# A change to a kernel

A Trainium2 kernel in raw Bass. Each change is traced through the code before it is run; then its result is given, and at the end why.

## The inputs

From the reference program:

~~~python
D_MODEL = 1024
BATCH = 1
SEQ = 256
DEPTH = 1
CHUNK = 64
Q_BLOCK = 128
D_A = D_MODEL // 2
N_A = 64
H_A = D_A // N_A
LORA_W = max(32, int(round(1.8 * D_A ** 0.5 / 32)) * 32)
LORA_A = max(32, int(round(1.8 * D_A ** 0.5 / 32)) * 32)
LORA_G = max(32, int(round(0.6 * D_A ** 0.8 / 32)) * 32)
LNX_EPS = 64e-5
D_B = D_MODEL // 2
HD_B = 64
H_B = D_B // HD_B
D_FF = ((8 * D_MODEL // 3 + 255) // 256) * 256
RMS_EPS = 1e-6
SHIFT_COLS = 3 * D_A + LORA_W + LORA_A + LORA_G
FOX_COLS = 3 * D_B + H_B
IN_COLS = SHIFT_COLS + FOX_COLS + 2 * D_MODEL
GRID_W = 64
CTX_LEN = 256
RET_HEADS = 4
RET_DK = 256
RET_DV = 512
RET_CHUNK = 128
FOURIER_GROUPS = 4
FOURIER_DG = 256
D_FF_2 = 2816
ROPE_BASE = 10000.0
EPS = 1e-6
N_MOD = 9
RET_QK = RET_HEADS * RET_DK
RET_V = RET_HEADS * RET_DV
FOURIER_W = FOURIER_GROUPS * FOURIER_DG
IN_COLS_2 = 2 * RET_QK + 2 * RET_V + FOURIER_W + 2 * D_MODEL
_drawn_inputs = setup_inputs
def setup_inputs(seed=0):
    out = dict(first_inputs(seed))
    for name, value in second_inputs(seed + 1).items():
        if name != "x":
            out[name + "_2"] = value
    return out
def setup_inputs(seed=0):
    import zlib
    import numpy as np
    out = dict(_drawn_inputs(seed))
    spreads = {}
    factors = {'rwkv_w_up': 8.0,
     'rwkv_a0': 5.093,
     'rwkv_k_k': 4.852,
     'rwkv_k_a': 3.773,
     'rwkv_lnx_g': 4.125,
     'rwkv_lnx_b': 8.0,
     'fox_q_norm': 7.586,
     'fox_k_norm': 8.0,
     'ffn2_norm': 2.987,
     'c_ctx_2': 3.62,
     'b_ada_2': 3.15,
     'norm_ffn1_2': 8.0,
     'norm_mix_2': 8.0,
     'ret_gn_w_2': 25.451,
     'norm_ffn2_2': 30.2,
     'norm_final_2': 8.094}
    for name, (base, spread) in spreads.items():
        noise = np.random.default_rng([zlib.crc32(name.encode()), seed]).standard_normal(out[name].shape)
        drawn = base * np.exp(spread * noise) if base else spread * noise
        out[name] = __import__('jax').numpy.asarray(drawn.astype(out[name].dtype))
    for name, factor in factors.items():
        out[name] = (out[name] * factor).astype(out[name].dtype)
    return out
~~~

## The kernel

This version passes the check below. Parts that the changes do not touch are left out, as marked.

~~~python
from contextlib import ExitStack
import numpy as np
import concourse.bass as bass
from concourse import mybir
F32 = mybir.dt.float32
F32R = mybir.dt.float32r
ALU = mybir.AluOpType
ACT = mybir.ActivationFunctionType
AX_X = mybir.AxisListType.X
P = 128
ROWS = 256
DM = 1024
KT = DM // P
# ... lines 14 to 20 left out
RH, RDV = 4, 512
UNIT = 2048
RING = 3
# ... lines 24 to 26 left out
PHASE = {}
def _phase(name, marks):
    PHASE[name] = len(MARKS)
# ... lines 30 to 51 left out
MARK0 = [0]
# ... lines 53 to 67 left out
NORM_H = {n: k for k, n in enumerate(("na", "nb", "nf", "nc", "ne", "ng", "nh", "ni"))}
# ... lines 69 to 77 left out
NPAR = _n
# ... lines 79 to 85 left out
def build(nc, stream, xin, params, consts, lora, bada, rope, dft, iota, out):
    with ExitStack() as ctx:
        sems = {}
        def S(name):
            if name not in sems:
                sems[name] = ctx.enter_context(nc.semaphore(name))
            return sems[name]
        def sb(name, shape, off, dt=F32):
            return nc.alloc_sbuf_tensor_at(name, shape, dt, offset=off)
# ... lines 95 to 102 left out
        A0 = CON0 + 9216
        B1, B2, C0 = HHI0 + 8192, HLO0 + 8192, XC0 + 8192
        RAW = [sb(f"RAW{i}", [P, UNIT], RAW0 + i * UNIT * 4) for i in range(RING)]
        W_HI = [sb(f"W_HI{i}", [P, UNIT], HI0 + i * UNIT * 4, F32R) for i in range(RING)]
        W_LO = [sb(f"W_LO{i}", [P, UNIT], LO0 + i * UNIT * 4, F32R) for i in range(RING)]
        H_HI = sb("H_HI", [P, 2, KT, ROWS], HHI0, F32R)
        H_LO = sb("H_LO", [P, 2, KT, ROWS], HLO0, F32R)
        XC = sb("XC", [P, 2, KT, ROWS], XC0)
        HID_HI = sb("HID_HI", [P, 2, 512], D0, F32R)
        HID_LO = sb("HID_LO", [P, 2, 512], D0 + 4096, F32R)
        SILU = sb("SILU", [P, 2, 512], D0 + 8192)
        PROD = sb("PROD", [P, 2, 512], D0 + 12288)
        NT = sb("NT", [P, KT, ROWS], D0 + 8192)
        NT2 = sb("NT2", [P, KT, ROWS], A0 + 47104)
        CON = sb("CON", [P, NCON], CON0)
        PAR = sb("PAR", [P, NPAR], CON0 + NCON * 4)
        off = (CON0 + (NCON + NPAR) * 4 + 31) // 32 * 32
        MOD = sb("MOD", [P, 72, 2], off)
        off += 576
# ... lines 122 to 127 stand in the diff
        off += 128
        LG = sb("LG", [P, 5, 8], off)
        off += 160
# ... lines 131 to 136 left out
        def par(name, i=0, n=1, rows=P):
            a = PCOLS[name][0]
            return PAR[0:rows, a + i:a + i + n]
# ... lines 140 to 193 left out
        RK = sb("RK", [P, 2, KT, ROWS], A0)
        RV = sb("RV", [P, 4, RH * RDV], A0 + 16384)
        RQ = sb("RQ", [P, KT, ROWS], A0 + 49152)
        ROPE = sb("ROPE", [P, 2, ROWS], A0 + 57344)
        RT = sb("RT", [P, 4, ROWS], A0 + 59392)
# ... lines 199 to 223 left out
        BK8 = [PS[:, i] for i in range(8)]
# ... lines 225 to 229 left out
        psum_ready = S("psum_ready")
        landed = [S(f"landed{i}") for i in range(RING)]
# ... lines 232 to 235 left out
        def split_hi(act, s, j=None, j0=0):
            if s >= NW:
                return
            u = raw(s)
            if j is None:
                act.wait_ge(landed[u % RING], 16 * (u // RING + 1))
                if s >= RING:
                    act.wait_ge(psum_ready, MARK0[s - RING + 1])
            else:
                act.wait_ge(landed[u % RING], (j - j0) * 16 + 16 * (u // RING + 1))
                act.wait_ge(psum_ready, (j - j0) * 12 + MARK0[s - RING + 1])
            nc.scalar.activation(W_HI[s % RING][:], RAW[u % RING][:], ACT.Copy).then_inc(hi_done, 1)
        def split_lo(dve, s, j=None, j0=0):
            if s >= NW:
                return
            u = raw(s)
            dve.wait_ge(hi_done, s + 1 if j is None else (j - j0) * 3 + s + 1)
            nc.vector.tensor_tensor(W_LO[s % RING][:], RAW[u % RING][:], W_HI[s % RING][:].bitcast(F32),
                                    ALU.subtract).then_inc(lo_done, 1)
        def three(acc, w_hi, w_lo, x_hi, x_lo, first, last):
            nc.tensor.matmul(acc, w_hi, x_hi, start=first, stop=False)
            nc.tensor.matmul(acc, w_hi, x_lo, start=False, stop=False)
            return nc.tensor.matmul(acc, w_lo, x_hi, start=False, stop=last)
# ... lines 259 to 265 stand in the diff
                kind, n = ORDER[u - RING]
                if kind == "w":
                    sp.wait_ge(lo_done, n + 1 if j is None else (j - j0) * 3 + n + 1)
                else:
                    sp.wait_ge(ada_used, n + 1)
            def load(u, j=None, j0=0):
# ... lines 272 to 274 left out
                sp.dma_start(RAW[u % RING][:], src).then_inc(landed[u % RING], 16)
            u = 0
            while u < NU:
# ... lines 278 to 284 left out
                    u += n // 3 * 3
                else:
                    load(u)
# ... lines 288 to 295 stand in the diff
            pool.dma_start(XC[:, 1], xin[1]).then_inc(S("ctx_in"), 16)
            pool.wait_ge(S("x_out1"), 8)
            pool.dma_start(ROPE[:], rope).then_inc(S("rope_in"), 16)
            pool.wait_ge(psum_ready, MARK0[PHASE["ret_g"]])
            pool.dma_start(IOTA[:], iota).then_inc(S("iota_in"), 16)
            pool.wait_ge(S("pv_done"), RH)
# ... lines 302 to 307 left out
        def _(pe):
            def wait_unit(s, j=None, j0=0):
                pe.wait_ge(lo_done, s + 1 if j is None else (j - j0) * 3 + s + 1)
# ... lines 311 to 315 left out
            def norm(name, tmp=NT):
                for k in range(KT):
                    norm_sum(name, k, tmp)
            def ffn(f, name, halves, h_name, then):
                n = halves * ROWS
                s0 = PHASE[name]
                rh = (lambda k: H_HI[:, 0:halves, k])
                rl = (lambda k: H_LO[:, 0:halves, k])
                def up(t, s, j=None, j0=0):
                    wait_unit(s, j, j0)
                    tt = f * FT + t
# ... lines 327 to 340 stand in the diff
                    pe.wait_ge(S("hid_lo"), a if j is None else (j - j0) * 2 + a)
                    sl = s % RING
                    for m in range(KT):
                        d = f * 88 + i * 8 + m
                        if d >= 4:
                            pe.wait_ge(S("down_added"), d - 3 if j is None else (j - j0) * 8 + d - 3)
                        for t in range(2):
                            c = (t * KT + m) * P
                            last = three(BK8[4 + m % 4][:, 0:n], W_HI[sl][:, c:c + P], W_LO[sl][:, c:c + P],
                                         HID_HI[:, t, 0:n], HID_LO[:, t, 0:n], t == 0, t == 1)
                        last.then_inc(psum_ready, 1)
                        if i == 10 and m >= 3:
                            norm_sum(then, m - 3)
                    if i == 10:
                        for k in range(5, KT):
                            norm_sum(then, k)
                up(0, s0)
                up(1, s0 + 1)
                with pe.Fori(1, 11) as j:
                    up(2, s0 + 2, j, 1)
                    down(0, s0 + 3, j, 1)
                    up(3, s0 + 4, j, 1)
                down(10, s0 + 32)
            def cols(name, banks, rhs_hi, rhs_lo, n, out_sem, kt=KT, tiles=2, first=None, behind=None):
                s0 = PHASE[name]
# ... lines 366 to 387 stand in the diff
                for q in range(n_chunks):
                    s = PHASE[name] + 2 * q
                    for half in range(2):
                        wait_unit(s + half)
                        for r, (h, r0) in enumerate(rts):
                            if half == 0 and (q * len(rts) + r) >= len(banks):
                                pe.wait_ge(S(out_sem), q * len(rts) + r - len(banks) + 1)
                            bank = BK8[banks[(q * len(rts) + r) % len(banks)]]
                            for k4 in range(4):
                                k = half * 4 + k4
                                sl = (s + half) % RING
                                c = k4 * 512
                                st, sp_ = (k == 0), (k == 7)
                                xh, xl = H_HI[:, h, k, r0:r0 + P], H_LO[:, h, k, r0:r0 + P]
# ... lines 402 to 405 left out
                            if half == 1 or r == len(rts) - 1:
                                last.then_inc(psum_ready, 1)
            ada_at = [0]
            def ada(n):
                for m in range(ada_at[0], min(ada_at[0] + n, ADA * 4)):
                    d, k, q = m // 4, m % 8, m // 8
                    u = RAW_OF[("a", d)]
                    if m == 0:
                        pe.wait_ge(S("sc_done"), 1)
                    if m % 4 == 0:
                        pe.wait_ge(landed[u % RING], 16 * (u // RING + 1))
                    z = MODR - 2 + MODR * k - 2 * q
                    last = nc.tensor.matmul(ADAP[0:MODR], SCZ[:, z:z + MODR], RAW[u % RING][:, (m % 4) * 512:(m % 4 + 1) * 512],
                                            start=(m == 0), stop=(m == ADA * 4 - 1))
                    if m % 4 == 3:
                        last.then_inc(ada_used, 1)
                ada_at[0] = min(ada_at[0] + n, ADA * 4)
            pe.wait_ge(S("con_in"), 16)
# ... lines 424 to 426 left out
            xh, xl = (lambda k: H_HI[:, 0, k]), (lambda k: H_LO[:, 0, k])
            cols("rwkv_in", [4, 5, 6, 0], xh, xl, ROWS, "pre_out", first=("norm_h", KT * NORM_H["nb"]))
            pe.wait_ge(S("pre_out"), 14)
            cols("fox_qk", [4, 5, 6, 0], xh, xl, ROWS, "fqk_out")
# ... lines 431 to 436 stand in the diff
                                        LOR[0:32, 0], start=True, stop=True)
            last.then_inc(S("lora_z"), 1)
            for i in range(IT):
# ... lines 440 to 466 left out
            pe.wait_ge(S("aa_done"), 1)
            spread(STA[:], 5, "bon")
            stat(TMP, 2, "fq")
# ... lines 470 to 476 stand in the diff
            pe.wait_ge(S("gg_done"), 1)
            for h in range(NH):
                if h >= 4 and h % 2 == 0:
# ... lines 480 to 631 left out
            cols("rwkv_proj", [0, 1, 2, 3], lambda k: YA_HI[:, k], lambda k: YA_LO[:, k], ROWS, "oa_out", kt=4, tiles=4)
            pe.wait_ge(S("yb_split"), 1)
            pe.wait_ge(S("oa_out"), 8)
# ... lines 635 to 641 stand in the diff
            norm("ne")
            ffn(2, "ffn3", 2, "ne", "ng")
            cols("ret_q", [4, 5, 6, 7], xh, xl, ROWS, "rq_out", first=("norm_h", KT * NORM_H["ng"]),
                 behind={0: lambda: norm("nh", NT2)})
            cols("ret_k", [0, 1, 2, 3], lambda k: H_HI[:, :, k], lambda k: H_LO[:, :, k], 512, "rk_out", first=("norm_h", KT * NORM_H["nh"]))
            pe.wait_ge(S("rq_out"), 8)
            pe.wait_ge(S("rk_out"), 8)
            rows("ret_v", 512, 4, [(0, 0), (0, P), (1, 0), (1, P)], [4, 5, 6, 7, 0, 1, 2, 3], "rv_out", 0)
            pe.wait_ge(S("rv_out"), 16)
            for h in range(RH + 1):
                if h < RH:
                    if h >= 1:
                        pe.wait_ge(S("pt_out"), h)
                    for kt in range(4):
                        half, k0 = kt // 2, (kt % 2) * P
# ... lines 657 to 679 left out
            pe.wait_ge(S("rn_done"), RH)
# ... lines 681 to 712 left out
            cols("out2", [4, 5, 0, 1], lambda k: M2_HI[:, k], lambda k: M2_LO[:, k], ROWS, "x_out2", first=("m2_split", 0),
                 behind={2: lambda: [norm_sum("ni", k) for k in range(3)], 3: lambda: [norm_sum("ni", k) for k in range(3, KT)]})
            ffn(3, "ffn4", 1, "ni", "nj")
# ... lines 716 to 721 stand in the diff
            def root(name):
                act.wait_ge(S("norm_ssq"), NORM[name] + 1)
                A(STD[:], NORM_BANK[name], ACT.Sqrt, scale=1.0 / DM, bias=par("epsr")).then_inc(S("norm_std"), 1)
            def round_rows(name, half, k, shift=None, tmp=NT):
                act.wait_ge(S("norm_t"), KT * NORM_H[name] + k + 1)
                if shift is None:
                    ins = A(H_HI[:, half, k], tmp[:, k], ACT.Copy)
                else:
                    ins = A(H_HI[:, half, k], tmp[:, k], ACT.Identity, bias=MOD[:, shift[0] + k, shift[1]:shift[1] + 1])
                ins.then_inc(S("norm_hi"), 1)
            def ffn(f, name, halves):
                n = halves * ROWS
                s0 = PHASE[name]
                def silu(t, mark, j=None, j0=0):
                    tt = f * FT + t
                    if tt >= 2:
                        act.wait_ge(S("hid_prod"), tt - 1 if j is None else (j - j0) * 2 + tt - 1)
                    act.wait_ge(psum_ready, mark if j is None else (j - j0) * 12 + mark)
                    A(SILU[:, t % 2, 0:n], BK8[2 * (t % 2)][:, 0:n], ACT.Silu).then_inc(S("silu"), 1)
                m0 = MARK0[s0]
                split_hi(act, s0 + 2)
                silu(0, m0 + 1)
                split_hi(act, s0 + 3)
                silu(1, m0 + 3)
                def body(j, j0, i):
                    s, m = s0 + 2 + 3 * (i - 1), m0 + 4 + 12 * (i - 1)
                    split_hi(act, s + 2, j, j0)
                    split_hi(act, s + 3, j, j0)
                    silu(2 * i, m + 1, j, j0)
                    split_hi(act, s + 4, j, j0)
                    silu(2 * i + 1, m + 11, j, j0)
                with act.Fori(1, 10) as j:
                    body(j, 1, 1)
# ... lines 755 to 771 stand in the diff
            for k in range(KT):
                round_rows("nb", 0, k)
            s0 = PHASE["rwkv_in"]
            m0 = MARK0[s0]
            for t in range(14):
                if t % 2 == 0:
                    split_hi(act, s0 + t // 2 + 2)
                act.wait_ge(psum_ready, m0 + t + 1)
# ... lines 780 to 782 left out
            for t in range(8):
                if t % 2 == 0:
                    split_hi(act, s0 + t // 2 + 2)
                act.wait_ge(psum_ready, m0 + t + 1)
# ... lines 787 to 791 left out
            for r in range(2):
                act.wait_ge(psum_ready, m0 + 2 + r)
# ... lines 794 to 808 left out
            A(STA[:], STA[:], ACT.Sqrt).then_inc(S("kk_rt"), 1)
            act.wait_ge(S("stat_sum"), STAT["fq"] + 1)
            act.wait_ge(S("stat_bc"), STAT["bon"] + 1)
            A(STA[:], BK8[2][0:NH, 0:ROWS], ACT.Sqrt, scale=1.0, bias=par("epsq", 0, 1, NH)).then_inc(S("fq_rt"), 1)
            act.wait_ge(S("stat_sum"), STAT["fk"] + 1)
            act.wait_ge(S("stat_bc"), STAT["fq"] + 1)
            A(STA[:], BK8[2][0:NH, 0:ROWS], ACT.Sqrt, scale=1.0 / 64, bias=par("epsr", 0, 1, NH)).then_inc(S("fk_rt"), 1)
            act.wait_ge(S("f_x"), 1)
            A(F3[:], F1[:], ACT.Abs).then_inc(S("f_act"), 1)
# ... lines 818 to 864 left out
            A(STA[:], BK8[2][0:NH, 0:ROWS], ACT.Sqrt, scale=1.0 / 64, bias=par("epsl", 0, 1, NH)).then_inc(S("var_rt"), 1)
            act.wait_ge(ada_used, ADA)
            A(MROW[:], ADAP[0:MODR], ACT.Copy).then_inc(S("mod_rows"), 1)
            for name, dst, banks, sem in (("rwkv_proj", OA, [0, 1, 2, 3], "oa_out"), ("fox_proj", OB, [4, 5, 6, 0], "ob_out")):
                s0 = PHASE[name]
                m0 = MARK0[s0]
                for t in range(8):
                    if t % 4 == 0:
# ... lines 873 to 878 stand in the diff
                for t in range(16):
                    if t in before:
                        before[t]()
                    if t % 2 == 0:
                        split_hi(act, s0 + t // 2 + 2)
                    if t >= 4:
# ... lines 885 to 908 stand in the diff
            for k in range(KT):
                square("ne", 0, k, "nd_x", k + 1)
            root("ne")
# ... lines 912 to 917 stand in the diff
            for k in range(2):
                square("nh", 1, k, "down_added", 256 + k + 1, NT2)
            for k in range(KT):
                round_rows("ng", 0, k, (24, 0))
                if k < 6:
                    square("nh", 1, k + 2, "down_added", 256 + k + 3, NT2)
            s0 = PHASE["ret_q"]
            split_hi(act, s0 + 2)
            root("nh")
            split_hi(act, s0 + 3)
            for k in range(KT):
                round_rows("nh", 1, k, (24, 1), NT2)
            split_hi(act, s0 + 4)
            split_hi(act, s0 + 5)
            s0 = PHASE["ret_k"]
            for h in range(RH):
                split_hi(act, s0 + h + 2)
# ... lines 935 to 940 stand in the diff
                split_hi(act, s0 + 2 * q + 3)
                for r in range(4):
                    act.wait_ge(psum_ready, MARK0[s0 + 2 * q + 1] + r + 1)
                    A(RV[:, r, 512 * q:512 * (q + 1)], BK8[[4, 5, 6, 7, 0, 1, 2, 3][(4 * q + r) % 8]], ACT.Copy).then_inc(S("rv_out"), 1)
            for h in range(RH + 1):
# ... lines 946 to 958 left out
                if h >= 1:
# ... lines 960 to 962 left out
                    A(RST[:, 0], BK8[7][:, 0:ROWS], ACT.Sqrt, scale=1.0 / RDV, bias=par("epsr")).then_inc(S("rvar_rt"), 1)
            s0 = PHASE["ret_g"]
            m0 = MARK0[s0]
            for t in range(16):
# ... lines 967 to 970 left out
                act.wait_ge(psum_ready, m0 + t + 1)
                A(SGG[:, t % 2], BK8[[4, 5, 6, 0][t % 4]][:, 0:ROWS], ACT.Silu).then_inc(S("rg_out"), 1)
            s0 = PHASE["four_in"]
            for q in range(2):
                split_hi(act, s0 + 2 * q + 2)
                split_hi(act, s0 + 2 * q + 3)
                for r in range(2):
                    act.wait_ge(psum_ready, MARK0[s0 + 2 * q + 1] + r + 1)
                    A(FX[:, r, 512 * q:512 * (q + 1)], BK8[2 * q + r], ACT.Copy).then_inc(S("fx_out"), 1)
            for q in range(8):
# ... lines 981 to 984 left out
                A(ZZ[:, (q // 2) % 2, q % 2, ROWS:512], BK8[4 + q % 2][:, ROWS:512], ACT.Copy, scale=-1.0).then_inc(S("zz_out"), 1)
            s0 = PHASE["ret_proj"]
            for t in range(8):
                split_hi(act, s0 + t + 2)
                act.wait_ge(psum_ready, MARK0[s0] + t + 1)
                A(OR[:, t], BK8[[2, 3, 6, 7][t % 4]][:, 0:ROWS], ACT.Copy).then_inc(S("or_out"), 1)
            s0 = PHASE["four_proj"]
            for t in range(8):
                if t % 2 == 0:
                    split_hi(act, s0 + t // 2 + 2)
                act.wait_ge(psum_ready, MARK0[s0] + t + 1)
                A(OF[:, t], BK8[[4, 5, 0, 1][t % 4]][:, 0:ROWS], ACT.Copy).then_inc(S("of_out"), 1)
# ... lines 997 to 1008 stand in the diff
        @block.vector
        def _(dve):
            V = nc.vector
            count = [0]
            def link(ins):
                count[0] += 1
                ins.then_inc(S("dve_link"), 1)
                dve.wait_ge(S("dve_link"), count[0])
            def scale(name, half, k, gain, dst, sem="norm_t"):
                V.scalar_tensor_tensor(out=dst[:, k], in0=XC[:, half, k], scalar=gain(k), in1=RSTD[:],
                                       op0=ALU.mult, op1=ALU.mult).then_inc(S(sem), 1)
            def rest(name, half, k, shift=None, tmp=NT):
                dve.wait_ge(S("norm_hi"), KT * NORM_H[name] + k + 1)
                hi = H_HI[:, half, k].bitcast(F32)
                if shift is None:
                    ins = V.tensor_tensor(H_LO[:, half, k], tmp[:, k], hi, ALU.subtract)
                else:
                    ins = V.scalar_tensor_tensor(out=H_LO[:, half, k], in0=tmp[:, k], scalar=MOD[:, shift[0] + k, shift[1]:shift[1] + 1],
                                                 in1=hi, op0=ALU.add, op1=ALU.subtract)
                ins.then_inc(S("norm_h"), 1)
            def reciprocal(name):
                dve.wait_ge(S("norm_std"), NORM[name] + 1)
                link(V.reciprocal(RSTD[:], STD[:]))
            def norm(name, half, gain, shift=None, tmp=NT):
                reciprocal(name)
                for k in range(KT + 2):
                    if k < KT:
                        scale(name, half, k, gain, tmp)
                    if k >= 2:
                        rest(name, half, k - 2, shift, tmp)
            def ffn(f, name, halves, gate):
# ... lines 1040 to 1042 left out
                def hidden(t, mark, dmark, j=None, j0=0):
# ... lines 1044 to 1046 left out
                    dve.wait_ge(psum_ready, x(mark, 12))
# ... lines 1048 to 1050 left out
                    if dmark is not None:
                        dve.wait_ge(psum_ready, x(dmark, 12))
# ... lines 1053 to 1056 left out
                def add(i, ms, mark, j=None, j0=0):
# ... lines 1058 to 1142 left out
            V.reciprocal(STA[:], STA[:]).then_inc(S("stat_st"), 1)
            dve.wait_ge(S("stat_bc"), STAT["kk"] + 1)
            link(V.tensor_tensor(KK[:], KK[:], pair(3), ALU.mult))
            dve.wait_ge(S("stat_sum"), STAT["bon"] + 1)
            V.tensor_copy(STA[:], BK8[2][0:NH, 0:ROWS]).then_inc(S("stat_st"), 1)
# ... lines 1148 to 1153 stand in the diff
                dve.wait_ge(S(f"{name}_rt"), 1)
                V.reciprocal(STA[:], STA[:]).then_inc(S("stat_st"), 1)
                dve.wait_ge(S("stat_bc"), STAT[name] + 1)
# ... lines 1157 to 1168 left out
            V.tensor_tensor(TMP[:], LS[:], SG[:], ALU.subtract).then_inc(S("ls_done"), 1)
            dve.wait_ge(S("f_act"), 3)
            link(V.tensor_tensor(F3[:], F3[:], F2[:], ALU.subtract))
            V.tensor_tensor_scan(STB[:], F4[:], F3[:], 0.0, ALU.mult, ALU.add).then_inc(S("lf_cum"), 1)
# ... lines 1173 to 1181 left out
            for h in range(NH + 1):
                if h < NH:
# ... lines 1184 to 1190 left out
                    V.tensor_tensor(SCO[:, h % 2, P:384], b[:, P:384], NCB[:, h], ALU.add).then_inc(S("sco_out"), 1)
# ... lines 1192 to 1224 left out
            for n in range(NC, 6 * NC):
                c = n % NC
                if n < 5 * NC:
                    dve.wait_ge(S("xz"), n - NC + 1)
                    V.tensor_tensor(XM[:, c], XM[:, c], heads(2 + n % 2), ALU.add).then_inc(S("x_out"), 1)
                dve.wait_ge(S("zx"), n - NC + 1)
                V.tensor_tensor(XT[:, c], XT[:, c], heads(4 + n % 2), ALU.add).then_inc(S("x_out"), 1)
# ... lines 1232 to 1239 left out
            for c in range(NC):
                dve.wait_ge(S("sa"), c + 1)
                for p in range(2):
                    V.tensor_tensor(AVR[0:CH, c].rearrange("p (i q v) -> p i q v", q=2, v=CH)[:, :, p],
                                    BK8[p][0:CH, 0:256].rearrange("p (i v) -> p i v", v=CH),
                                    UM[:, c].rearrange("p (i q) v -> p i q v", q=2)[:, :, p], ALU.add).then_inc(S("sa_out"), 1)
# ... lines 1246 to 1258 left out
            V.reciprocal(STA[:], STA[:]).then_inc(S("stat_st"), 1)
# ... lines 1260 to 1264 left out
            link(V.tensor_tensor(YY[:], YY[:], BO[:], ALU.add))
            link(V.tensor_tensor(YY[:], YY[:], GG[:], ALU.mult))
            link(V.tensor_copy(YA_HI[:], YY[:]))
# ... lines 1268 to 1276 stand in the diff
                                 ADAP[:, 0:4 * MODR].rearrange("p (j q n) -> p j q n", j=4, n=2), ALU.add))
            for g, (chunk, who, m) in enumerate(((1, 0, "m1"), (1, 1, "m1"), (4, 0, "m2"), (4, 1, "m2"), (7, 0, "m3"))):
                V.scalar_tensor_tensor(out=GAIN[:, g], in0=MOD[:, 8 * chunk:8 * chunk + 8, who], scalar=1.0, in1=par(m, 0, 8),
                                       op0=ALU.add, op1=ALU.mult)
            for g, (chunk, who, f) in enumerate(((2, 0, 0.5), (2, 1, 0.5), (5, 0, 1.0), (8, 0, 0.5))):
# ... lines 1282 to 1287 stand in the diff
                dve.wait_ge(S(ob_sem), 8)
                for m in range(KT):
                    split_lo(dve, s0 + m + 2)
# ... lines 1291 to 1301 left out
            def out_add(name, banks, gate, sem):
                s0 = PHASE[name]
                for m in range(KT):
                    if m % 2 == 0:
                        split_lo(dve, s0 + m // 2 + 2)
# ... lines 1307 to 1320 stand in the diff
            link(V.tensor_tensor(LG[:, 0], LG[:, 0], LG[:, 1], ALU.mult))
            link(V.tensor_tensor(LG[:, 1], LG[:, 0], LG[:, 0], ALU.mult))
            link(V.tensor_scalar(LG[:, 2], LG[:, 1], 1.0 / 17, None, ALU.mult))
# ... lines 1324 to 1326 left out
            link(V.tensor_scalar(LG[:, 1], par("dec", 0, 8), 0.0, None, ALU.min))
            link(V.scalar_tensor_tensor(out=LG[:, 4], in0=LG[:, 2], scalar=-2.0, in1=LG[:, 1], op0=ALU.mult, op1=ALU.add))
            link(V.tensor_scalar(LG[:, 3], LG[:, 4], -1.0, None, ALU.mult))
            for h in range(RH):
# ... lines 1331 to 1367 stand in the diff
                last = V.tensor_scalar(T2[:, kt], IOTA[:], par("jcol", kt), 0.0, ALU.subtract, ALU.min)
            link(last)
            def decay_arg(h):
                link(V.tensor_scalar(DD[:, 0:2], T1[:], LG[:, 4, h:h + 1], None, ALU.mult))
                V.scalar_tensor_tensor(out=DD[:, 0:2], in0=T2[:], scalar=LG[:, 3, 4 + h:5 + h], in1=DD[:, 0:2],
                                       op0=ALU.mult, op1=ALU.add).then_inc(S("d_arg"), 1)
            decay_arg(0)
            for h in range(RH + 1):
# ... lines 1376 to 1388 left out
                if h >= 1:
# ... lines 1390 to 1392 left out
                    V.scalar_tensor_tensor(out=ro, in0=BK8[6][:, 0:ROWS].unsqueeze(1).to_broadcast([P, 4, ROWS]), scalar=-1.0 / RDV,
                                           in1=ro, op0=ALU.mult, op1=ALU.add).then_inc(S("ro_c"), 1)
# ... lines 1395 to 1397 left out
                if h >= 1:
                    dve.wait_ge(S("rvar_rt"), h)
                    V.reciprocal(RST[:, 1], RST[:, 0]).then_inc(S("rn_rec"), 1)
                    dve.wait_ge(S("rn_rec"), h)
                    V.tensor_tensor(ro, ro, RST[:, 1].unsqueeze(1).to_broadcast([P, 4, ROWS]), ALU.mult).then_inc(S("rn_done"), 1)
            dve.wait_ge(S("rn_done"), RH)
            s0 = PHASE["ret_g"]
            for t in range(16):
# ... lines 1406 to 1412 left out
                V.tensor_tensor(R_LO[:, t], RO[:, t], R_HI[:, t].bitcast(F32), ALU.subtract).then_inc(S("r_split"), 1)
# ... lines 1414 to 1431 left out
def _tiles(w, kt=KT):
# ... lines 1433 to 1453 left out
def _stream(i):
# ... lines 1455 to 1458 left out
    s0 = r0 + 32 + 32 + 96
# ... lines 1460 to 1465 left out
    out += list(_units(_tiles(w["rwkv_proj"][0], 4), 4)) + list(_units(_tiles(w["fox_proj"][0], 4), 4))
# ... lines 1467 to 1483 left out
    ada = _row_units(w["w_ada_2"][0])
    assert len(out) == NW and len(ada) == ADA
    return np.ascontiguousarray(np.stack([out[n] if kind == "w" else ada[n] for kind, n in ORDER]))
def _params(i):
    w = {n: np.asarray(a) for n, a in i.items()}
    par = np.zeros((P, NPAR), np.float32)
# ... lines 1490 to 1545 left out
def _arrays(i):
    w = {n: np.asarray(i[n]) for n in ("x", "ctx_2", "rwkv_w_up", "rwkv_a_up", "rwkv_g_up")}
    xin = np.stack([w[n][0].T.reshape(KT, P, ROWS).transpose(1, 0, 2) for n in ("x", "ctx_2")])
# ... lines 1549 to 1564 left out
~~~

## The check

Each version is built for the chip and then run in the instruction-level simulator with its race detector on. The run must end, and the outputs must be finite and agree with the reference within bounds. A version can fail by a data race, a semaphore race, a deadlock, NaN or inf, wrong values, a read of memory that it has not written, or a refusal by the build. The simulator fills memory that was never written with NaN and refuses most reads of bytes that still belong to an earlier tile.

## Change 1, to the kernel above

~~~diff
--- before.py
+++ after.py
@@ -122,6 +122,8 @@
         SCZ = sb("SCZ", [P, MODR * (KT + 1) - 2], off)
         off += (MODR * (KT + 1) - 2) * 4
         off = (off + 31) // 32 * 32
+        DUM = sb("DUM", [P, 1], off)
+        off += 32
         GAIN = sb("GAIN", [P, 5, 8], off)
         off += 160
         GATE = sb("GATE", [P, 4, 8], off)
@@ -259,7 +261,10 @@
         block = ctx.enter_context(nc.Block())
         @block.sync
         def _(sp):
-            sp.dma_start(XC[:, 0], xin[0]).then_inc(S("x_in"), 16)
+            sp.dma_start(PAR[:], params).then_inc(S("par_in"), 16)
+            sp.dma_start(XC[:, 0, 0:4], xin[0, :, 0:4]).then_inc(S("x_in0"), 16)
+            sp.dma_start(XC[:, 0, 4:8], xin[0, :, 4:8]).then_inc(S("x_in1"), 16)
+            sp.dma_start(CON[:, 0:256], consts[:, 0:256]).then_inc(S("con_in"), 16)
             def free_raw(u, j=None, j0=0):
                 if u < RING:
                     return
@@ -288,8 +293,8 @@
                     u += 1
         @block.gpsimd
         def _(pool):
-            pool.dma_start(CON[:], consts).then_inc(S("con_in"), 16)
-            pool.dma_start(PAR[:], params).then_inc(S("par_in"), 16)
+            pool.wait_ge(landed[0], 16)
+            pool.dma_start(CON[:, 256:], consts[:, 256:]).then_inc(S("masks_in"), 16)
             pool.dma_start(LW[:], lora).then_inc(S("lw_in"), 16)
             pool.dma_start(MOD[:], bada).then_inc(S("bada_in"), 16)
             pool.wait_ge(psum_ready, MARK0[PHASE["fox_proj"]])
@@ -327,14 +332,15 @@
                     if tt >= 2:
                         pe.wait_ge(S("hid_prod"), tt - 1 if j is None else (j - j0) * 2 + tt - 1)
                     sl = s % RING
-                    for w in range(2):
-                        acc = BK8[2 * (t % 2) + w][:, 0:n]
-                        for k in range(KT):
-                            if t == 0 and w == 0:
-                                pe.wait_ge(S("norm_h"), KT * NORM_H[h_name] + k + 1)
-                            c = (w * KT + k) * P
-                            last = three(acc, W_HI[sl][:, c:c + P], W_LO[sl][:, c:c + P], rh(k), rl(k), k == 0, k == KT - 1)
-                        last.then_inc(psum_ready, 1)
+                    for w, k in ([(w, k) for k in range(KT) for w in range(2)] if t == 0 else
+                                 [(w, k) for w in range(2) for k in range(KT)]):
+                        if t == 0 and w == 0:
+                            pe.wait_ge(S("norm_h"), KT * NORM_H[h_name] + k + 1)
+                        c = (w * KT + k) * P
+                        last = three(BK8[2 * (t % 2) + w][:, 0:n], W_HI[sl][:, c:c + P], W_LO[sl][:, c:c + P],
+                                     rh(k), rl(k), k == 0, k == KT - 1)
+                        if k == KT - 1:
+                            last.then_inc(psum_ready, 1)
                 def down(i, s, j=None, j0=0):
                     wait_unit(s, j, j0)
                     a = f * FT + 2 * i + 2
@@ -366,22 +372,22 @@
                 units = [s for s in range(s0, NW) if s < s0 + {"rwkv_in": 7, "fox_qk": 4, "rwkv_proj": 2, "fox_proj": 2,
                          "gates": 8, "out": 4, "ret_k": 4, "ret_q": 4, "ret_g": 8, "ret_proj": 8, "four_proj": 4,
                          "gates2": 8, "out2": 4}[name]]
-                tile = 0
                 for s in units:
                     wait_unit(s)
-                    for w in range(tiles):
-                        if tile >= len(banks):
+                    turns = s == s0 and first is not None
+                    for w, k in ([(w, k) for k in range(kt) for w in range(tiles)] if turns else
+                                 [(w, k) for w in range(tiles) for k in range(kt)]):
+                        tile = (s - s0) * tiles + w
+                        if k == 0 and tile >= len(banks):
                             pe.wait_ge(S(out_sem), tile - len(banks) + 1)
-                        acc = BK8[banks[tile % len(banks)]][:, 0:n]
-                        for k in range(kt):
-                            if tile == 0 and first is not None:
-                                pe.wait_ge(S(first[0]), first[1] + k + 1)
-                            c = (w * kt + k) * P
-                            sl = s % RING
-                            last = three(acc, W_HI[sl][:, c:c + P], W_LO[sl][:, c:c + P], rhs_hi(k), rhs_lo(k),
-                                         k == 0, k == kt - 1)
-                        last.then_inc(psum_ready, 1)
-                        tile += 1
+                        if turns and w == 0:
+                            pe.wait_ge(S(first[0]), first[1] + k + 1)
+                        c = (w * kt + k) * P
+                        sl = s % RING
+                        last = three(BK8[banks[tile % len(banks)]][:, 0:n], W_HI[sl][:, c:c + P], W_LO[sl][:, c:c + P],
+                                     rhs_hi(k), rhs_lo(k), k == 0, k == kt - 1)
+                        if k == kt - 1:
+                            last.then_inc(psum_ready, 1)
                     if behind is not None and s - s0 in behind:
                         behind[s - s0]()
             def rows(name, chunk, n_chunks, rts, banks, out_sem, k0):
@@ -431,6 +437,7 @@
             rows("fox_v", DA, 1, [(0, 0), (0, P)], [1, 2], "fv_out", 0)
             pe.wait_ge(S("fqk_out"), 8)
             pe.wait_ge(S("lw_in"), 16)
+            pe.wait_ge(S("masks_in"), 16)
             pe.wait_ge(S("lora_act"), 1)
             for i in range(IT):
                 last = nc.tensor.matmul(BK8[3 + i // 2][:, (i % 2) * ROWS:(i % 2 + 1) * ROWS], LW[0:32, 0, i * P:(i + 1) * P],
@@ -470,7 +477,7 @@
             spread(STA[:], 3, "fq")
             stat(TMP, 2, "fk")
             spread(STA[:], 5, "fk")
-            ada(4)
+            ada(14)
             pe.wait_ge(S("lf_cum"), 1)
             pe.wait_ge(S("fq_norm"), 1)
             pe.wait_ge(S("fk_norm"), 1)
@@ -635,7 +642,7 @@
             cols("fox_proj", [4, 5, 6, 0], lambda k: YB_HI[:, k], lambda k: YB_LO[:, k], ROWS, "ob_out", kt=4, tiles=4)
             pe.wait_ge(S("ob_out"), 8)
             pe.wait_ge(S("mod_out"), 1)
-            cols("gates", [0, 1, 2, 3], xh, xl, ROWS, "gate_out", behind={2: lambda: norm("nf", NT2)})
+            cols("gates", [0, 1, 2, 3], xh, xl, ROWS, "gate_out", behind={0: lambda: norm("nf", NT2)})
             cols("out", [4, 5, 6, 3], lambda k: M_HI[:, k], lambda k: M_LO[:, k], ROWS, "x_out1", first=("m_split", 0),
                  behind={2: lambda: [norm_sum("nc", k) for k in range(3)], 3: lambda: [norm_sum("nc", k) for k in range(3, KT)]})
             ffn(1, "ffn2", 1, "nc", "nd")
@@ -716,6 +723,8 @@
         @block.scalar
         def _(act):
             A = nc.scalar.activation
+            def load_sqrt():
+                A(DUM[:], par("one"), ACT.Sqrt)
             def square(name, half, k, sem, v, tmp=NT):
                 act.wait_ge(S(sem), v)
                 A(tmp[:, k], XC[:, half, k], ACT.Square).then_inc(S("norm_sq"), 1)
@@ -755,17 +764,19 @@
                 body(None, 0, 10)
                 split_hi(act, s0 + 34)
             act.wait_ge(S("par_in"), 16)
+            load_sqrt()
+            for k in range(KT):
+                square("na", 0, k, f"x_in{k // 4}", 16)
+            root("na")
+            split_hi(act, 0)
+            for k in range(KT):
+                round_rows("na", 0, k)
+            split_hi(act, 1)
             act.wait_ge(S("scz_zero"), 1)
             A(SCZ[:, MODR - 2:].rearrange("p (k n) -> p k n", n=MODR)[:, :, 0:2],
               par("c", 0, 16).rearrange("p (k n) -> p k n", n=2), ACT.Silu).then_inc(S("sc_done"), 1)
-            for k in range(KT):
-                square("na", 0, k, "x_in", 16)
-            root("na")
-            split_hi(act, 0)
-            for k in range(KT):
-                round_rows("na", 0, k)
-            split_hi(act, 1)
             ffn(0, "ffn1", 1)
+            load_sqrt()
             for k in range(KT):
                 square("nb", 0, k, "down_added", 80 + k + 1)
             root("nb")
@@ -873,6 +884,9 @@
                         split_hi(act, s0 + t // 4 + 2)
                     act.wait_ge(psum_ready, m0 + t + 1)
                     A(dst[:, t], BK8[banks[t % 4]][:, 0:ROWS], ACT.Copy).then_inc(S(sem), 1)
+                    if name == "fox_proj" and t == 5:
+                        for k in range(KT):
+                            square("nf", 1, k, "ctx_in", 16, NT2)
             def gates(name, dst, banks, out_sem, used_sem, before={}):
                 s0 = PHASE[name]
                 m0 = MARK0[s0]
@@ -885,24 +899,21 @@
                         act.wait_ge(S(used_sem), (t - 4) // 2 + 1)
                     act.wait_ge(psum_ready, m0 + t + 1)
                     A(dst[:, t % 4], BK8[banks[t % 4]][:, 0:ROWS], ACT.Sigmoid).then_inc(S(out_sem), 1)
-            act.wait_ge(S("mod_out"), 1)
             gates("gates", SGA, [0, 1, 2, 3], "gate_out", "gate_used",
-                  before={1: lambda: [square("nf", 1, k, "ctx_in", 16, NT2) for k in range(KT)],
-                          7: lambda: root("nf"),
-                          10: lambda: [round_rows("nf", 1, k, (0, 1), NT2) for k in range(4)],
-                          12: lambda: [round_rows("nf", 1, k, (0, 1), NT2) for k in range(4, KT)]})
+                  before={3: lambda: root("nf"),
+                          6: lambda: [round_rows("nf", 1, k, (0, 1), NT2) for k in range(4)],
+                          8: lambda: [round_rows("nf", 1, k, (0, 1), NT2) for k in range(4, KT)]})
             for n in range(4):
                 split_hi(act, PHASE["out"] + n + 2)
                 if n == 3:
+                    load_sqrt()
                     for k in range(KT):
                         square("nc", 0, k, "x_out1", k + 1)
             root("nc")
             for k in range(KT):
                 round_rows("nc", 0, k)
             ffn(1, "ffn2", 1)
-            A(LG[:, 0], par("dec", 0, 8), ACT.Abs).then_inc(S("dec_a"), 1)
-            act.wait_ge(S("dec_a"), 1)
-            A(LG[:, 0], LG[:, 0], ACT.Exp, scale=-1.0).then_inc(S("dec_a"), 1)
+            load_sqrt()
             for k in range(KT):
                 square("nd", 0, k, "down_added", 168 + k + 1)
             root("nd")
@@ -912,6 +923,7 @@
             for k in range(KT):
                 round_rows("ne", 0, k, (0, 0))
             ffn(2, "ffn3", 2)
+            load_sqrt()
             for k in range(KT):
                 square("ng", 0, k, "down_added", 256 + k + 1)
             root("ng")
@@ -935,6 +947,9 @@
                 for w in range(2):
                     act.wait_ge(S("rk_x"), 2 * h + w + 1)
                     A(RK[:, 1, 2 * h + w], BK8[(2 * h + w) % 4][:, ROWS:512], ACT.Copy).then_inc(S("rk_out"), 1)
+            A(LG[:, 0], par("dec", 0, 8), ACT.Abs).then_inc(S("dec_a"), 1)
+            act.wait_ge(S("dec_a"), 1)
+            A(LG[:, 0], LG[:, 0], ACT.Exp, scale=-1.0).then_inc(S("dec_a"), 1)
             s0 = PHASE["ret_v"]
             for q in range(4):
                 split_hi(act, s0 + 2 * q + 2)
@@ -997,12 +1012,14 @@
             gates("gates2", SG2, [2, 3, 6, 7], "gate2_out", "gate2_used")
             for s in range(PHASE["out2"], PHASE["out2"] + 4):
                 split_hi(act, s + 2)
+            load_sqrt()
             for k in range(KT):
                 square("ni", 0, k, "x_out2", k + 1)
             root("ni")
             for k in range(KT):
                 round_rows("ni", 0, k, (48, 0))
             ffn(3, "ffn4", 1)
+            load_sqrt()
             for k in range(KT):
                 square("nj", 0, k, "down_added", 344 + k + 1)
             root("nj")
@@ -1148,6 +1165,7 @@
             dve.wait_ge(S("gg_done"), 1)
             dve.wait_ge(S("stat_bc"), STAT["bon"] + 1)
             link(V.tensor_tensor(BO[:], V_, pair(5), ALU.mult))
+            dve.wait_ge(S("masks_in"), 16)
             dve.wait_ge(S("fqk_out"), 8)
             for name, X, g in (("fq", FQ, "qn"), ("fk", FK, "kn")):
                 V.tensor_tensor(TMP[:], X[:], X[:], ALU.mult).then_inc(S("stat_in"), 1)
@@ -1268,9 +1286,8 @@
             V.tensor_tensor(YA_LO[:], YY[:], YA_HI[:].bitcast(F32), ALU.subtract).then_inc(S("ya_split"), 1)
             link(V.tensor_copy(YB_HI[:], YB[:]))
             V.tensor_tensor(YB_LO[:], YB[:], YB_HI[:].bitcast(F32), ALU.subtract).then_inc(S("yb_split"), 1)
-            for name in ("rwkv_proj", "fox_proj"):
-                for u in range(2):
-                    split_lo(dve, PHASE[name] + u + 2)
+            for u in range(2):
+                split_lo(dve, PHASE["rwkv_proj"] + u + 2)
             dve.wait_ge(S("mod_tr"), 1)
             dve.wait_ge(S("bada_in"), 16)
             link(V.tensor_tensor(MOD[:].rearrange("p (q j) n -> p j q n", j=4), MOD[:].rearrange("p (q j) n -> p j q n", j=4),
@@ -1282,6 +1299,8 @@
                 last = V.tensor_scalar(GATE[:, g], MOD[:, 8 * chunk:8 * chunk + 8, who], f, None, ALU.mult)
             last.then_inc(S("mod_out"), 1)
             dve.wait_ge(S("mod_out"), 1)
+            for u in range(2):
+                split_lo(dve, PHASE["fox_proj"] + u + 2)
             def gates(name, sg, mt, oa, ob, hi, lo, out_sem, used_sem, split_sem, oa_sem, ob_sem, behind={}):
                 s0 = PHASE[name]
                 dve.wait_ge(S(oa_sem), 8)
@@ -1307,14 +1326,55 @@
                     dve.wait_ge(psum_ready, MARK0[s0] + m + 1)
                     V.scalar_tensor_tensor(out=XC[:, 0, m], in0=BK8[banks[m % 4]][:, 0:ROWS], scalar=gate(m), in1=XC[:, 0, m],
                                            op0=ALU.mult, op1=ALU.add).then_inc(S(sem), 1)
+            def scale_nf(k0, k1):
+                for k in range(k0, k1):
+                    scale("nf", 1, k, lambda k: GAIN[:, 1, k:k + 1], NT2)
+            def rest_nf(k0, k1):
+                for k in range(k0, k1):
+                    rest("nf", 1, k, (0, 1), NT2)
             gates("gates", SGA, MT, OA, OB, M_HI, M_LO, "gate_out", "gate_used", "m_split", "oa_out", "ob_out",
-                  behind={3: lambda: [reciprocal("nf")] + [scale("nf", 1, k, lambda k: GAIN[:, 1, k:k + 1], NT2) for k in range(4)],
-                          4: lambda: [scale("nf", 1, k, lambda k: GAIN[:, 1, k:k + 1], NT2) for k in range(4, KT)],
-                          5: lambda: [rest("nf", 1, k, (0, 1), NT2) for k in range(4)],
-                          6: lambda: [rest("nf", 1, k, (0, 1), NT2) for k in range(4, KT)]})
+                  behind={1: lambda: [reciprocal("nf"), scale_nf(0, 2)], 2: lambda: scale_nf(2, 5),
+                          3: lambda: [scale_nf(5, 8), rest_nf(0, 1)], 4: lambda: rest_nf(1, 4), 5: lambda: rest_nf(4, 7),
+                          6: lambda: rest_nf(7, 8)})
             out_add("out", [4, 5, 6, 3], lambda m: 1.0, "x_out1")
             norm("nc", 0, lambda k: par("n2", k))
             ffn(1, "ffn2", 1, half_)
+            reciprocal("nd")
+            for k in range(KT):
+                scale("nd", 0, k, lambda k: par("nf", k), XC[:, 0], "nd_x")
+            norm("ne", 0, lambda k: GAIN[:, 0, k:k + 1], (0, 0))
+            ffn(2, "ffn3", 2, lambda h, m: GATE[:, h, m:m + 1])
+            norm("ng", 0, lambda k: GAIN[:, 2, k:k + 1], (24, 0))
+            split_lo(dve, PHASE["ret_q"] + 2)
+            reciprocal("nh")
+            for k in range(KT):
+                scale("nh", 1, k, lambda k: GAIN[:, 3, k:k + 1], NT2)
+            split_lo(dve, PHASE["ret_q"] + 3)
+            def rotate(ps_e, ps_o, dst, h, sem):
+                link(V.tensor_tensor(RT[:, 0], ps_e, ROPE[:, 0], ALU.mult))
+                V.tensor_tensor(RT[:, 2], ps_e, ROPE[:, 1], ALU.mult).then_inc(S(sem), 1)
+                link(V.tensor_tensor(RT[:, 1], ps_o, ROPE[:, 1], ALU.mult))
+                V.tensor_tensor(RT[:, 3], ps_o, ROPE[:, 0], ALU.mult).then_inc(S(sem), 1)
+                dve.wait_ge(S(sem), 2 * h + 2)
+                V.tensor_tensor(dst[:, 2 * h], RT[:, 0], RT[:, 1], ALU.subtract)
+                link(V.tensor_tensor(dst[:, 2 * h + 1], RT[:, 2], RT[:, 3], ALU.add))
+            dve.wait_ge(S("rope_in"), 16)
+            s0 = PHASE["ret_q"]
+            for h in range(RH):
+                if h >= 2:
+                    split_lo(dve, s0 + h + 2)
+                dve.wait_ge(psum_ready, MARK0[s0] + 2 * h + 2)
+                rotate(BK8[4 + (2 * h) % 4][:, 0:ROWS], BK8[4 + (2 * h + 1) % 4][:, 0:ROWS], RQ, h, "rq_out")
+                if h == 0:
+                    for k in range(KT):
+                        rest("nh", 1, k, (24, 1), NT2)
+            s0 = PHASE["ret_k"]
+            for h in range(RH):
+                split_lo(dve, s0 + h + 2)
+                dve.wait_ge(psum_ready, MARK0[s0] + 2 * h + 2)
+                rotate(BK8[(2 * h) % 4][:, 0:ROWS], BK8[(2 * h + 1) % 4][:, 0:ROWS], RK[:, 0], h, "rk_x")
+            for s in range(PHASE["ret_v"], PHASE["ret_v"] + 8):
+                split_lo(dve, s + 2)
             dve.wait_ge(S("dec_a"), 2)
             link(V.tensor_scalar(LG[:, 1], LG[:, 0], 2.0, None, ALU.add))
             link(V.reciprocal(LG[:, 1], LG[:, 1]))
@@ -1331,37 +1391,6 @@
                 V.tensor_scalar(LB[:, h, 0:2], par("jcol", 2, 2), LG[:, 4, h:h + 1], None, ALU.mult)
                 last = V.tensor_scalar(LB[:, h, 2:4], par("jcol", 4, 2), LG[:, 4, 4 + h:5 + h], None, ALU.mult)
             link(last)
-            reciprocal("nd")
-            for k in range(KT):
-                scale("nd", 0, k, lambda k: par("nf", k), XC[:, 0], "nd_x")
-            norm("ne", 0, lambda k: GAIN[:, 0, k:k + 1], (0, 0))
-            ffn(2, "ffn3", 2, lambda h, m: GATE[:, h, m:m + 1])
-            norm("ng", 0, lambda k: GAIN[:, 2, k:k + 1], (24, 0))
-            split_lo(dve, PHASE["ret_q"] + 2)
-            norm("nh", 1, lambda k: GAIN[:, 3, k:k + 1], (24, 1), NT2)
-            split_lo(dve, PHASE["ret_q"] + 3)
-            def rotate(ps_e, ps_o, dst, h, sem):
-                link(V.tensor_tensor(RT[:, 0], ps_e, ROPE[:, 0], ALU.mult))
-                V.tensor_tensor(RT[:, 2], ps_e, ROPE[:, 1], ALU.mult).then_inc(S(sem), 1)
-                link(V.tensor_tensor(RT[:, 1], ps_o, ROPE[:, 1], ALU.mult))
-                V.tensor_tensor(RT[:, 3], ps_o, ROPE[:, 0], ALU.mult).then_inc(S(sem), 1)
-                dve.wait_ge(S(sem), 2 * h + 2)
-                V.tensor_tensor(dst[:, 2 * h], RT[:, 0], RT[:, 1], ALU.subtract)
-                link(V.tensor_tensor(dst[:, 2 * h + 1], RT[:, 2], RT[:, 3], ALU.add))
-            dve.wait_ge(S("rope_in"), 16)
-            s0 = PHASE["ret_q"]
-            for h in range(RH):
-                if h >= 2:
-                    split_lo(dve, s0 + h + 2)
-                dve.wait_ge(psum_ready, MARK0[s0] + 2 * h + 2)
-                rotate(BK8[4 + (2 * h) % 4][:, 0:ROWS], BK8[4 + (2 * h + 1) % 4][:, 0:ROWS], RQ, h, "rq_out")
-            s0 = PHASE["ret_k"]
-            for h in range(RH):
-                split_lo(dve, s0 + h + 2)
-                dve.wait_ge(psum_ready, MARK0[s0] + 2 * h + 2)
-                rotate(BK8[(2 * h) % 4][:, 0:ROWS], BK8[(2 * h + 1) % 4][:, 0:ROWS], RK[:, 0], h, "rk_x")
-            for s in range(PHASE["ret_v"], PHASE["ret_v"] + 8):
-                split_lo(dve, s + 2)
             dve.wait_ge(S("iota_in"), 16)
             for kt in range(2):
                 V.tensor_scalar(T1[:, kt], IOTA[:], par("jcol", kt), 0.0, ALU.subtract, ALU.max)
~~~

### Trace

1. Hunks in order.
 - `DUM` [P,1], 32 bytes, before `GAIN`.
 - sync: `PAR`, two halves of `XC[:, 0]` (`x_in0`, `x_in1`), `CON[:, 0:256]` (`con_in`).
 - pool: wait `landed[0]`, rest of `CON` (`masks_in`).
 - PE `ffn.up`: t == 0 runs k outside w, banks 0 and 1.
 - PE `cols`: the same on the first unit when `first` is given.
 - PE: wait `masks_in`; `ada(4)` becomes `ada(14)`; the `nf` norm moves behind gates unit 0.
 - ACT: `load_sqrt` added in several places; SCZ Silu moved; `nf` squares inside fox_proj at t == 5; `mod_out` wait dropped; gates `before` keys 3, 6, 8; `dec_a` pair moved after ret_k.
 - DVE: wait `masks_in`; fox_proj splits after `mod_out`; `nf` pieces at `behind` 1 to 6; `LG` block moved after the ret_v splits; `norm("nh")` opened up, with its `rest` part run after the first `rotate` of ret_q.

2. `DUM`. `load_sqrt` does `A(DUM[:], par("one"), ACT.Sqrt)`. The first call follows `act.wait_ge(S("par_in"), 16)`, so the parameters have landed. Nothing printed reads `DUM`, and only ACT writes it. Whether `one` is in `PCOLS`, and whether 32 more bytes still end below `A0 = CON0 + 9216`, sits in omitted lines. The growth is small and no total can be formed.

3. Input DMAs. Squares of `na` wait `f"x_in{k // 4}"`: k = 0..3 on `x_in0`, k = 4..7 on `x_in1`, each 16, matching the slices 0:4 and 4:8. DVE's `scale("na")` runs after `norm_std`, which ACT raises after all eight squares. `pool.wait_ge(landed[0], 16)`: can a second load confuse it? Unit 3's load waits `lo_done` 1, which needs unit 0 split after `landed[0]` reached 16, so the count 16 belongs to unit 0 alone. Which masks lie above column 256, and who else reads them, is in omitted lines; PE and DVE both gain `masks_in` waits at the start of the lora and fq parts.

4. `up` at t = 0. Pairs run (0,0), (1,0), (0,1), ..., (1,7). Accumulators are `BK8[0]` and `BK8[1]`. Could a start flag of one group clear the other? The Trainium skill's PSUM page limits the clearing to one bank, and these are two banks. The `norm_h` wait sits at w == 0, before both uses of k. `psum_ready` still rises twice, first at (0,7), then at (1,7), so the marks hold.

5. `cols`. `tile = (s - s0) * tiles + w` matches the old counter. With `rwkv_in`, the first unit has tiles 0 and 1, banks 4 and 5; no `out_sem` wait falls there, since `len(banks)` is 4. Last trip: s - s0 = 6, tiles 12 and 13, waits 9 and 10, as before. Closed.

6. `ada(14)`. Matmuls m..m+13 consume units in order; a later ada unit's load waits for `ada_used` of earlier ada units, which PE itself raises. `ORDER` is omitted, so its first dependency on a weight unit cannot be traced.

7. fox_proj splits on DVE. `mod_tr` now comes before the splits of gates units 0 and 1. PE from `cols("rwkv_proj")` to `cols("gates")` shows no `mod_tr` producer, so it lies earlier in PE order; ACT's `MROW` also precedes its rwkv_proj loop. The fox_proj units themselves are still split before that wait (`rwkv_proj + 2, + 3`). No cycle.

8. `nf` in gates. ACT t = 3 runs `root`, needing PE's norm after unit 0, which needs only the squares. At t = 6, rows 0..3 need `norm_t` from `scale_nf(0, 2)` and `scale_nf(2, 5)`, at DVE m = 1 and 2, whose tiles 4 and 5 ACT finished at t = 4, 5. At t = 8, rows 4..7 need `scale_nf(5, 8)` at m = 3, tiles 6 and 7. `rest_nf(4, 7)` at m = 5 follows. No cycle. The dropped `mod_out` wait is covered by `norm_t`, which DVE raises after waiting `mod_out`. The squares at fox_proj t == 5 write `NT2` while PE may still read `YB_HI` and `YB_LO` for tiles 6 and 7; their offsets are omitted, so this cannot be decided.

9. `dec_a` and `LG`. ACT writes `LG[:, 0]` after its ret_k loop; DVE waits `dec_a` 2 after its ret_v splits. ACT's ret_k waits on `rk_x` come from DVE work placed before that wait. `LG` is used next by `decay_arg`, later on DVE. Closed.

10. The `nh` rows. DVE now runs `reciprocal("nh")`, eight `scale` into `NT2`, `split_lo(ret_q + 3)`, the `rope_in` wait, then `rotate(..., RQ, 0, "rq_out")`, and only then `rest("nh", 1, k, (24, 1), NT2)`. Do `RQ` and `NT2` share bytes?
 - `NT2 = sb("NT2", [P, KT, ROWS], A0 + 47104)` is 8 × 256 × 4 = 8192 bytes: A0 + 47104 to A0 + 55296, 1024 bytes per k.
 - `RQ = sb("RQ", [P, KT, ROWS], A0 + 49152)` runs to A0 + 57344.
 - `RQ[:, 0]` begins 2048 bytes into `NT2`, so it is exactly `NT2[:, 2]`, and `RQ[:, 1]` is `NT2[:, 3]`.

 The old code completed every `rest("nh")` before the first rotate, so the sharing was harmless there.

11. Readers of `NT2[:, 2]` and `NT2[:, 3]` after the scales. ACT: `round_rows("nh", 1, k, (24, 1), NT2)`, each after `norm_t` k + 1, raising `norm_hi`. DVE: `rest`, after `norm_hi`. Writer: rotate h = 0, `V.tensor_tensor(dst[:, 2 * h], RT[:, 0], RT[:, 1], ALU.subtract)` and the linked add into `dst[:, 1]`.

12. Does any wait put ACT's reads before that write? DVE's waits after the scales are:
 - `hi_done` for ret_q unit 3, raised by `split_hi(act, s0 + 3)`, which stands before the `round_rows("nh")` loop on ACT;
 - `rope_in`, from pool;
 - `psum_ready` at `MARK0[s0] + 2`, raised at the end of ret_q unit 0;
 - its own `dve_link` and `rq_out`.

 None follows ACT's read of row 2 or 3. The first `norm_hi` wait for `nh` is in `rest`, after the write. So ACT's read and DVE's write of the same 2048 bytes per partition are unordered.

13. Suppose ACT happens to win. `rest("nh")` at k = 2 then takes `in0=NT2[:, 2]`, which now holds `RQ[:, 0]`; `H_LO` becomes rotated query plus shift minus `hi`, and `hi + lo` is wrong for two of the eight row blocks feeding ret_k and ret_v. The values are finite and wrong on every schedule. This lies behind the race, which a happens-before detector meets at the rotate or the ACT read.

14. Remaining: the `load_sqrt` calls beside ffn and `out2` add no waits, and the ng squares with `nh` squares are untouched.

15. Weighing. The certain fault is the `RQ` write over live `NT2` rows: unordered against ACT's `round_rows`, and destructive for DVE's own `rest`. The race comes first, with wrong values as the consequence if it were not reported. The step 8 overlap is only possible. The forecast is a data race.

Verdict before the run: it fails with a data race (chance of passing: 4 in 100).

### Result

The version read memory that it had not written, or went out of bounds.

~~~text
RuntimeError: Attempt to read data for sbuf tensor NT2_66 (id: 23) accessed memory that's potentially conflicting with
  - RQ_132 (line 94, 
~~~

## Trying a fix

Steps 10 to 13 found it: the refused read of `NT2_66` (id: 23) conflicts with `RQ_132`, allocated at line 94; the message is cut there. All eight `rest` calls must precede the first rotate, since `RQ` rows 0 to 5 cover `NT2` rows 2 to 7.

~~~diff
--- before.py
+++ after.py
@@ -1359,4 +1359,6 @@
                 V.tensor_tensor(dst[:, 2 * h], RT[:, 0], RT[:, 1], ALU.subtract)
                 link(V.tensor_tensor(dst[:, 2 * h + 1], RT[:, 2], RT[:, 3], ALU.add))
+            for k in range(KT):
+                rest("nh", 1, k, (24, 1), NT2)
             dve.wait_ge(S("rope_in"), 16)
             s0 = PHASE["ret_q"]
@@ -1366,7 +1368,4 @@
                 dve.wait_ge(psum_ready, MARK0[s0] + 2 * h + 2)
                 rotate(BK8[4 + (2 * h) % 4][:, 0:ROWS], BK8[4 + (2 * h + 1) % 4][:, 0:ROWS], RQ, h, "rq_out")
-                if h == 0:
-                    for k in range(KT):
-                        rest("nh", 1, k, (24, 1), NT2)
             s0 = PHASE["ret_k"]
             for h in range(RH):
~~~

Each `rest` waits for `norm_hi`, and the first `link` in `rotate` covers the `rest` calls, so both readers of every `NT2` row finish before `RQ` is written. ACT can supply those rows: it needs `norm_t` and ret_q unit 0, neither of which waits for `rotate`. The split of ret_q unit 3 still comes first, and no count or space total changes. The open risk is a second fault hidden by this one, such as the `nf` squares over `NT2` near the `YB` reads or the longer `ada` run. Chance of passing: 77 in 100.

The patched version passed the check.

The run confirms that the moved `rest` calls cure the fault; the patched version was not run on a chip. "All eight `rest` calls must precede the first rotate" is false: that rotate writes only `NT2` rows 2 and 3, so `rest` 0 to 3 before it and 4 to 7 before the second would do. The patch adds that extra order and gives up the first rotate's overlap with ACT's rounding. No hunk was tested alone.

## Why change 1 failed

The deciding rule is the check's: most reads of bytes belonging to another tile are refused. Before the change, `norm("nh", ..., NT2)` finished every `rest`, each behind `norm_hi`, before any rotate.

By the code's order a chip would be harmed: `H_LO` rows 2 and 3 would be built from rotated queries (not run).

The trace in hindsight. The cause was found in steps 10 to 13; the forecast failed in step 15: "The race comes first, with wrong values as the consequence if it were not reported." It assumed that the race detector would speak before anything else, and step 13 named only wrong values for the late `rest`. The printed check says that the simulator "refuses most reads of bytes that still belong to an earlier tile", and two names over the same bytes are such a case. The late `rest` that step 13 found is certain on every schedule. It pointed to a refused read, the result that came. The message, cut as it is, names the two tensors and not the reading instruction, so the read that was refused may have been the late `rest` or ACT's `round_rows`.

The ACT race is real by the printed waits, and the patched version does not have it: each `rest` waits for `norm_hi` before any rotate. The overlap that step 8 left open concerns `nf` in `NT2`, which the patch leaves as it was; the patched version passed with it.

When a change delays the last reads of a scratch buffer past the first write to another buffer, compare their byte ranges; most reads under the old name after that write are refused by this simulator as foreign-tile reads, a result to name beside a race on the same bytes.
